# A change to a kernel

A Trainium2 kernel in raw Bass. Each change is traced through the code before it is run; then its result is given, and at the end why.

## The inputs

From the reference program:

~~~python
D_MODEL = 1024
BATCH = 1
SEQ = 512
DEPTH = 1
CTX_LEN = 256
GRID_W = 64
HEAD_DIM = 128
N_HEADS_GDN = 4
N_HEADS_RET = 4
W_GDN = N_HEADS_GDN * HEAD_DIM
W_RET = N_HEADS_RET * HEAD_DIM
MIX_WIDTH = W_GDN + W_RET
IN_COLS = 4 * W_GDN + 4 * N_HEADS_GDN + 4 * W_RET
CONV_K = 5
CHUNK = 64
D_FF = ((8 * D_MODEL + 3 * 256 - 1) // (3 * 256)) * 256
ROPE_THETA = 10000.0
ROPE_SEQ_PAIRS = 16
ROPE_ROW_PAIRS = 24
ROPE_COL_PAIRS = 24
HALF = HEAD_DIM // 2
NORM_EPS = 1e-6
DEPTH_2 = 2
D_CONV = D_MODEL
CONV_GROUPS = 8
SHORT_CONV_K = 3
D_RNN = D_MODEL
RNN_HEADS = 4
RNN_HEAD_DIM = D_RNN // RNN_HEADS
RNN_CONV_K = 4
LRU_C = 8.0
N_BRANCH = 2
D_FF_2 = 2816
D_IN = 3 * D_CONV + 2 * D_RNN + N_BRANCH * D_MODEL
SPLITS = (D_CONV, 2 * D_CONV, 3 * D_CONV, 3 * D_CONV + D_RNN, 3 * D_CONV + 2 * D_RNN)
ALPHA = (2.0 * DEPTH_2) ** 0.25
BETA = (8.0 * DEPTH_2) ** -0.25
LN_EPS = 1e-5
_drawn_inputs = setup_inputs
def setup_inputs(seed=0):
    out = dict(first_inputs(seed))
    for name, value in second_inputs(seed + 1).items():
        if name != "x":
            out[name + "_2"] = value
    return out
def setup_inputs(seed=0):
    import zlib
    import numpy as np
    out = dict(_drawn_inputs(seed))
    spreads = {}
    factors = {'gdn_norm_g': 3.252,
     'ret_norm_g': 2.932,
     'b_merge_2': 4.31,
     'rc_b_2': 3.503,
     'rg_b_2': 6.706}
    for name, (base, spread) in spreads.items():
        noise = np.random.default_rng([zlib.crc32(name.encode()), seed]).standard_normal(out[name].shape)
        drawn = base * np.exp(spread * noise) if base else spread * noise
        out[name] = jnp.asarray(drawn.astype(out[name].dtype))
    for name, factor in factors.items():
        out[name] = (out[name] * factor).astype(out[name].dtype)
    return out
~~~

## The kernel

This version passes the check below. Parts that the changes do not touch are left out, as marked.

~~~python
from contextlib import ExitStack, contextmanager
import numpy as np
import concourse.bass as bass
from concourse import mybir
F32 = mybir.dt.float32
F32R = mybir.dt.float32r
U8 = mybir.dt.uint8
ALU = mybir.AluOpType
ACT = mybir.ActivationFunctionType
P = 128
D = 1024
KT = D // P
CTX, LAT = 256, 512
TOK = CTX + LAT
H = 4
NC = TOK // P
NCC = CTX // P
FF = 2816
FT = FF // P
LAYERS = 2
GRID_W, ROPE_THETA = 64, 10000.0
SEQ_PAIRS, ROW_PAIRS, COL_PAIRS = 16, 24, 24
EPS, LN_EPS = 1e-6, 1e-5
ALPHA = (2.0 * LAYERS) ** 0.25
LRU_C = 8.0
HSCALE = float(P) ** -0.5
TILES = 8
SLOTS, RAW = 4, 2
N_PROJ = 7 * H + 1 + H
PARTS = 6
N_HEAD = N_PROJ + PARTS * KT
N_B1 = N_HEAD + KT + 2 * FT + FT
N_LAYER = 2 * 3 * FT + 3 * KT + 5 * H + 4 * KT + KT
N_CHUNKS = N_B1 + LAYERS * N_LAYER
N_STREAM = N_CHUNKS + SLOTS
assert N_LAYER % SLOTS == 0
ADA_M = PARTS * KT
_o = 0
def _cols(n):
    global _o
    _o += n
    return _o - n
C_COND, C_ADAB, C_GMIX, C_GFFN = _cols(2 * KT), _cols(ADA_M), _cols(KT), _cols(KT)
C_CONV, C_GDNG, C_RETG, C_FING = _cols(12 * 5), _cols(1), _cols(1), _cols(KT)
C_DTB, C_ALOG, C_RETL = _cols(8), _cols(8), _cols(8)
C_UP, C_DOWN = _cols(1), _cols(1)
C_LAY = _o
L_SC, L_RC, L_RCB, L_RGB, L_BM, L_LNG, L_LNB, L_AP, L_C8, L_N8 = 0, 24, 56, 64, 80, 96, 120, 144, 152, 160
L_W = 168
C_W = C_LAY + LAYERS * L_W
LAYER_STEPS = 157
DOWN = (4, 5, 6, 7, 0, 1, 2, 3)
N_SP = NC * 8 + 8 + LAYERS * KT
class Tally:
    def __init__(self, start=0):
        self.base, self.k = start, 0
    def up(self, n=1):
        self.k += n
        return self.base + self.k
    @property
    def now(self):
        return self.base + self.k
@contextmanager
def rounds(engine, count, *pers):
    starts = [(t.base, t.k) for t, _ in pers]
    with engine.Fori(0, count) as i:
        for t, n in pers:
            t.base, t.k = i * n + (t.base + t.k), 0
        yield i
        for t, n in pers:
            assert t.k == n, (t.k, n)
    for (t, n), (base, k) in zip(pers, starts):
        t.base, t.k = base, k + count * n
def f32(ap):
    return ap.bitcast(F32)
def build(nc, x_in, stream, params, consts, masks, rope, out, upto=99):
    ctx = ExitStack()
    with ctx:
        base = 16512
        KB = 1024
        def at(name, off, shape, dt=F32):
            return nc.alloc_sbuf_tensor_at(name, shape, dt, offset=base + off)
# ... lines 83 to 89 left out
        xin = at("xin", 48 * KB, [P, KT, TOK])
# ... lines 91 to 95 left out
        rkT = at("rkT", 88 * KB, [P, H, TOK])
        rvtok = at("rvtok", 100 * KB, [P, NC, H * P])
        zs = at("zs", 112 * KB, [P, H, LAT])
        rgs = at("rgs", 120 * KB, [P, H, LAT])
        rope_sb = at("rope_sb", 112 * KB, [P, 2 * TOK + 2 * LAT])
        lmask = at("lmask", 128 * KB, [P, 14, P], U8)
        masks_in = at("masks_in", 40 * KB, [P, 14 * P])
        cst1 = at("cst1", 130 * KB, [P, 3, P])
        Dsum = at("Dsum", 132 * KB, [P, H, P])
        tok = at("tok", 134 * KB, [P, 10, NC * 8])
        XO = 136 * KB
        X = at("X", XO, [P, KT, LAT])
        big = [at(f"big{i}", XO + i * 3104, [P, 776]) for i in range(5)]
        WO = XO + 16 * KB
# ... lines 110 to 112 left out
        MO = WO + 40 * KB
# ... lines 114 to 127 left out
        tmp = [at(f"tmp{i}", to + i * 2 * KB, [P, LAT]) for i in range(4)]
# ... lines 129 to 134 left out
        MT = 96 * KB
        mt = [at(f"mt{i}", MT + i * 2080, [P, LAT + 3]) for i in range(15)]
        sg = at("sg", 128 * KB, [P, 2, LAT])
        ps = [ctx.enter_context(nc.psum_tensor(f"ps{i}", [P, 512], F32)) for i in range(8)]
        pair = lambda j: (acts[:, j, 0, :], acts[:, j, 1, :])
        def sem(name):
            return ctx.enter_context(nc.semaphore(name))
# ... lines 142 to 144 left out
        s_act = sem("act")
        s_arow = sem("arow")
        s_acol = sem("acol")
        s_part = sem("part")
        s_ath = sem("ath")
        s_aux_done = sem("aux_done")
        s_aux_in = sem("aux_in")
        s_aux_read = sem("aux_read")
        s_beta = sem("beta")
        s_cdone = sem("cdone")
        s_cs = sem("cs")
        s_csil = sem("csil")
        s_cst = sem("cst")
# ... lines 158 to 192 left out
        s_kg = [sem(f"kg{d}") for d in range(2)]
        s_kv = [sem(f"kv{d}") for d in range(2)]
        s_lg = sem("lg")
        s_lo = sem("lo")
        s_m2 = sem("m2")
        s_merge = sem("merge")
        s_mg = sem("mg")
        s_mh = sem("mh")
        s_mlo = sem("mlo")
        s_msq = sem("msq")
        s_na = [sem(f"na{d}") for d in range(2)]
        s_nwT = [sem(f"nwT{d}") for d in range(2)]
        s_out = sem("out")
# ... lines 206 to 216 left out
        s_rm4 = sem("rm4")
# ... lines 218 to 220 left out
        s_rope = sem("rope")
# ... lines 222 to 226 left out
        s_sil = sem("sil")
# ... lines 228 to 234 left out
        s_sum = sem("sum")
# ... lines 236 to 248 left out
        s_xin = sem("xin")
# ... lines 250 to 255 left out
        s_yaf = sem("yaf")
        s_yah = sem("yah")
        s_yb = sem("yb")
        s_ybh = sem("ybh")
        s_yf = sem("yf")
        s_yh = sem("yh")
        items = [(kind, h) for kind in ("k", "v", "rk", "rq", "q", "z", "rg") for h in range(H)] + [("ab", 0)]
        WHOLE, CONV, NORMED, ROPED = ("k", "v", "rk", "ab"), ("k", "v", "q"), ("k", "q"), ("rk", "rq")
        count = lambda kinds: [sum(k in kinds for k, _ in items[:i + 1]) for i in range(len(items))]
        n_aux, n_c, n_conv = count(NORMED + ROPED), count(CONV + ROPED), count(CONV)
        n_last_rope = max(i for i, (k, _) in enumerate(items) if k in ROPED)
        pbuf = lambda j: big[j % 2]
        cbuf = lambda j: big[2 + j % 2]
        n_ada = [0 if i // 4 + 2 >= PARTS else (3, 3, 2, 0)[i % 4] for i in range(len(items))]
        turned = [(kind, c) for kind in ("k", "v", "rk") for c in range(NC)]
        order = (list(range(NC)), list(range(NCC))[::-1] + list(range(NCC, NC))[::-1])
        mats = tmp[3][:, :].rearrange("p (a n) -> p a n", a=4)
        gates = ((tmp[0][:, :], tmp[1][:, :]), (sg[:, 0, :], sg[:, 1, :]))
        block = ctx.enter_context(nc.Block())
        @block.sync
        def _(sp):
            sp.dma_start(prm[:, :], params).then_inc(s_prm, 16)
            def load_chunk(n, slot):
                sp.dma_start(raw[:, slot, :, :].rearrange("p k n -> p (k n)"),
                             stream[bass.ds(n, 1), :, :].rearrange("a p n -> (a p) n")).then_inc(s_raw[slot], 16)
            load_chunk(0, 0)
            load_chunk(1, 1)
            sp.dma_start(ident[:, :], consts[:, 0:P]).then_inc(s_cst, 16)
            sp.dma_start(ones[:, :], consts[:, P:2 * P]).then_inc(s_cst, 16)
            sp.dma_start(cst1[:, :, :].rearrange("p a n -> p (a n)"), consts[:, 2 * P:5 * P]).then_inc(s_cst, 16)
            sp.dma_start(masks_in[:, :], masks).then_inc(s_cst, 16)
            sp.dma_start(tmp[3][:, :], consts[:, 5 * P:9 * P]).then_inc(s_rm4, 16)
            sp.dma_start(rope_sb[:, :], rope).then_inc(s_rope, 16)
            split = Tally()
            body = (N_STREAM - RAW) // RAW
            with rounds(sp, body, (split, RAW)) as i:
                for s in range(RAW):
                    sp.wait_ge(s_lo, split.up())
                    load_chunk(i * RAW + RAW + s, s)
            for n in range(RAW + body * RAW, N_STREAM):
                sp.wait_ge(s_lo, split.up())
                load_chunk(n, n % RAW)
        @block.gpsimd
        def _(pool):
            hi = Tally()
            def low_part(slot):
                pool.wait_ge(s_hi, hi.up())
                nc.gpsimd.tensor_tensor(w_lo[:, slot, :, :], raw[:, slot % RAW, :, :],
                                        f32(w_hi[:, slot, :, :]), ALU.subtract).then_inc(s_lo, 1)
            with rounds(pool, N_STREAM // SLOTS, (hi, SLOTS)):
                for slot in range(SLOTS):
                    low_part(slot)
            for slot in range(N_STREAM % SLOTS):
                low_part(slot)
        @block.tensor
        def _(pe):
# ... lines 312 to 314 left out
            def chunk(outs, ready=None):
                s = slot[0] % SLOTS
                slot[0] += 1
                pe.wait_ge(s_hi, n_hi.up())
                for k in range(TILES):
                    if ready:
                        ready(k)
                    for o, xh, xl, start, stop in outs(k):
                        mm(o, w_hi[:, s, k, :], xh, start=start, stop=False, skip_group_check=True)
                        mm(o, w_hi[:, s, k, :], xl, start=False, stop=False, skip_group_check=True)
                pe.wait_ge(s_lo, n_lo.up())
                for k in range(TILES):
                    for o, xh, xl, start, stop in outs(k):
                        last = mm(o, w_lo[:, s, k, :], xh, start=False, stop=stop, skip_group_check=True)
                last.then_inc(s_done, 1)
            def part_chunk(k, banks):
                sl = slot[0] % SLOTS
                slot[0] += 1
                pe.wait_ge(s_hi, n_hi.up())
                pe.wait_ge(s_lo, n_lo.up())
                ch, cl = (cpart[:, a, 2 * k:2 * k + 2] for a in range(2))
                for half in range(2):
                    o = ps[banks[half]][0:2, :]
                    wh, wl = (w[:, sl, 4 * half:4 * half + 4, :].rearrange("p a n -> p (a n)") for w in (w_hi, w_lo))
                    mm(o, ch, wh, start=(k == 0), stop=False, skip_group_check=True)
                    mm(o, cl, wh, start=False, stop=False, skip_group_check=True)
                    last = mm(o, ch, wl, start=False, stop=(k == KT - 1), skip_group_check=True)
                last.then_inc(s_done, 1)
            def turn_part(part, bank):
                pe.wait_ge(s_arow, part + 1)
                for m in range(KT):
                    last = nc.tensor.transpose(ps[bank][:, 2 * m:2 * m + 2], arow[0:2, m * P:(m + 1) * P],
                                               ident[0:2, 0:2])
                last.then_inc(s_acol, 1)
            pe.wait_ge(s_csil, 3)
            for k in range(KT):
                part_chunk(k, (0, 1))
            for k in range(2):
                part_chunk(k, (2, 3))
            pe.wait_ge(s_cst, 64)
            pe.wait_ge(s_acc, 1)
            mm(ps[4][:, 0:CTX], ones[:, :], big[2][:, 0:CTX], start=True, stop=True)
            mm(ps[5][:, :], ones[:, :], big[2][:, CTX:TOK], start=True, stop=True).then_inc(s_ss, 1)
            turn_part(0, 6)
            for k in range(2, KT):
                part_chunk(k, (2, 3))
            turn_part(1, 7)
            part_k = 2 * KT
            for i, (kind, h) in enumerate(items + [(None, 0)] * 2):
                if kind:
                    if i >= 2:
                        pe.wait_ge(s_pread, i - 1)
                    L, C = ps[2 * (i % 2)], ps[2 * (i % 2) + 1]
                    s = slice(CTX, TOK)
                    def outs(k, whole=kind in WHOLE):
                        r = [(L[:, :], h1[:, k, 0, CTX:TOK], h1[:, k, 1, CTX:TOK], k == 0, k == KT - 1)]
                        if whole:
                            r.append((C[:, 0:CTX], h1[:, k, 0, 0:CTX], h1[:, k, 1, 0:CTX], k == 0, k == KT - 1))
                        return r
                    chunk(outs, ready=(lambda k: pe.wait_ge(s_h1, k + 1)) if i == 0 else None)
                    for _ in range(n_ada[i]):
                        if part_k % KT == 0:
                            pe.wait_ge(s_part, part_k // KT)
                        part_chunk(part_k % KT, (6, 7))
                        part_k += 1
                    if i % 4 == 3 and i // 4 + 2 < PARTS:
                        turn_part(i // 4 + 2, 6)
                if i >= 2:
                    kind, h = items[i - 2]
                    j = i - 2
                    if kind in NORMED + ROPED:
                        pe.wait_ge(s_aux_in, n_aux[j])
                        if n_aux[j] >= 2:
                            pe.wait_ge(s_aux_read, n_aux[j] - 1)
                        w = ones[:, :] if kind in NORMED else cst1[:, 2, :]
                        src = cbuf(j) if kind in NORMED else pbuf(j)
                        if kind == "k":
                            mm(ps[5][:, 0:CTX], w, src[:, 0:CTX], start=True, stop=True)
# ... lines 393 to 399 left out
                    if kind == "ab":
                        pe.wait_ge(s_pread, j + 1)
                        pe.wait_ge(s_part, PARTS)
                        for c in range(NC):
                            last = nc.tensor.transpose(ps[6][:, 16 * c:16 * c + 16],
                                                       pbuf(j)[0:16, c * P:(c + 1) * P], ident[0:16, 0:16])
                        last.then_inc(s_abt, 1)
            pe.wait_ge(s_pread, len(items))
            pe.wait_ge(s_aux_read, n_aux[len(items) - 1])
            for q in range(H):
                sl = slot[0] % SLOTS
                slot[0] += 1
                pe.wait_ge(s_hi, n_hi.up())
                pe.wait_ge(s_lo, n_lo.up())
                for t in range(NC):
                    for kk in range(2):
# ... lines 416 to 427 left out
            mm(ps[7][:, 192:240], ones[:, :], g, start=True, stop=True).then_inc(s_cum, 1)
            pe.wait_ge(s_fin, n_aux[-1])
            pe.wait_ge(s_sil, 12)
            for j, (src, c) in enumerate(turned):
# ... lines 432 to 439 left out
                last.then_inc(s_turn, 1)
            pe.wait_ge(s_turned, len(turned))
            if upto < 2:
                return
# ... lines 444 to 481 left out
            for s in range(NC):
                both = [(d, order[d][s], 4 * d, gt[d]) for d in range(2)]
                for d, c, b, t in both:
                    cs = slice(c * P, (c + 1) * P)
                    U = cst1[:, d, :]
# ... lines 487 to 583 left out
            def x_outs(bank, wait=None):
                return lambda k: [(bank[:, :], *pair(k), k == 0, k == KT - 1)]
# ... lines 586 to 590 left out
                def tile(j, k):
                    xh, xl = pair(first + k)
                    o, s = ps[banks[j]][:, :], slots[j]
                    mm(o, w_hi[:, s, k, :], xh, start=(k == 0), stop=False, skip_group_check=True)
                    mm(o, w_hi[:, s, k, :], xl, start=False, stop=False, skip_group_check=True)
                    return mm(o, w_lo[:, s, k, :], xh, start=False, stop=(k == KT - 1), skip_group_check=True)
# ... lines 597 to 606 left out
            def x_ready():
                pe.wait_ge(s_xlo, n_x.up())
# ... lines 609 to 658 left out
                def product(i, m):
                    for j, s in enumerate(slots):
                        hh, hl = pair(8 + FT - 2 + j)
                        mm(ps[m][:, :], w_hi[:, s, m, :], hh, start=False, stop=False, skip_group_check=True)
                        mm(ps[m][:, :], w_hi[:, s, m, :], hl, start=False, stop=False, skip_group_check=True)
                        last = mm(ps[m][:, :], w_lo[:, s, m, :], hh, start=False, stop=(j == 1),
                                  skip_group_check=True)
                    if i < KT - 1:
                        last.then_inc(s_out, 1)
                    else:
                        last.then_inc(s_done, 2)
                normed(seq, product, mean)
            n_y = Tally()
            def product(i, m):
                if i == 0:
                    opening(DOWN[:4], lambda: pe.wait_ge(s_y, n_y.up()))
                elif i >= SLOTS:
                    chunk(x_outs(ps[m]))
# ... lines 677 to 685 left out
            with rounds(pe, LAYERS, *tallies):
# ... lines 687 to 705 left out
                    def gate_outs(t):
                        g, m, k = t // 4, (t // 2) % 2, t % 2
                        return [(ps[4 + 2 * g + m][:, :], *pair(32 + k), k == 0, k == 1)]
# ... lines 709 to 729 left out
                def product(i, m):
                    if i == 0:
                        opening((0, 1, 2, 3), lambda: pe.wait_ge(s_mlo, n_mix["mlo"].up()), first=24)
                    elif i >= SLOTS:
                        chunk(lambda k: [(ps[m][:, :], *pair(24 + k), k == 0, k == KT - 1)])
# ... lines 735 to 737 left out
        def _(act):
            A = nc.scalar.activation
            step = Tally()
            def link(ins):
                ins.then_inc(s_act, 1)
                act.wait_ge(s_act, step.up())
            slot = [0]
            loaded, used = [Tally(), Tally()], Tally()
            def hi_part():
                s = slot[0] % SLOTS
                slot[0] += 1
                act.wait_ge(s_raw[s % RAW], loaded[s % RAW].up(16))
                A(w_hi[:, s, :, :], raw[:, s % RAW, :, :], ACT.Copy).then_inc(s_hi, 1)
            def done():
                act.wait_ge(s_done, used.up())
                hi_part()
            chunks = lambda n: ((used, n), (loaded[0], 8 * n), (loaded[1], 8 * n))
            act.dma_start(xin[:, :, :], x_in).then_inc(s_xin, 16)
            act.wait_ge(s_prm, 16)
            A(csil[:, :], prm[:, C_COND:C_COND + 2 * KT], ACT.Silu).then_inc(s_csil, 1)
            act.wait_ge(s_csil, 1)
            A(cpart[:, 0, :], csil[:, :], ACT.Copy).then_inc(s_csil, 1)
            for _ in range(SLOTS):
                hi_part()
            act.wait_ge(s_xin, 16)
            for k in range(KT):
                if k >= 2:
                    act.wait_ge(s_sqadd, k - 1)
                A(big[k % 2][:, 0:TOK], xin[:, k, :], ACT.Square).then_inc(s_sq, 1)
                done()
            act.wait_ge(s_ss, 1)
# ... lines 769 to 777 left out
            for i in range(n + 2):
                if i < n:
                    kind, h = items[i]
                    L, C = ps[2 * (i % 2)], ps[2 * (i % 2) + 1]
                    done()
                    if kind in CONV + ROPED + ("ab",):
                        b = pbuf(i)
                        if i >= 2:
                            act.wait_ge(s_cdone, n_c[i - 2])
                        if i >= 2 and items[i - 2][0] in ROPED:
                            act.wait_ge(s_aux_done, n_aux[i - 2])
                    if kind in CONV:
                        off, o2 = (2, CTX + 6) if kind != "q" else (2, 2)
                        if i < 2 or (kind == "q" and h < 2):
                            z = epsc[:, 2:4]
                            A(b[:, 0:2], z, ACT.Copy)
                            if kind != "q":
                                A(b[:, CTX + 2:CTX + 4], z, ACT.Copy)
                                A(b[:, CTX + 4:CTX + 6], z, ACT.Copy)
                                A(b[:, TOK + 6:TOK + 8], z, ACT.Copy)
# ... lines 798 to 802 left out
                    elif kind in ROPED:
                        if kind == "rk":
                            A(b[:, 0:CTX], C[:, 0:CTX], ACT.Copy)
                            link(A(b[:, CTX:TOK], L[:, :], ACT.Copy))
                        else:
                            link(A(b[:, 0:LAT], L[:, :], ACT.Copy))
                        act.sem_inc(s_pread, 1)
                        act.sem_inc(s_aux_in, 1)
                    elif kind == "ab":
                        A(b[0:16, 0:CTX], C[0:16, 0:CTX], ACT.Copy)
                        A(b[0:16, CTX:TOK], L[0:16, :], ACT.Copy).then_inc(s_pread, 1)
                    else:
                        if kind == "z" and h == 0:
                            act.wait_ge(s_fin, n_aux[n_last_rope])
                        A((zs if kind == "z" else rgs)[:, h, :], L[:, :], ACT.Silu).then_inc(s_pread, 1)
                    for _ in range(n_ada[i]):
                        done()
                j = i - 1
                if 0 <= j < n and items[j][0] in CONV:
                    kind, h = items[j]
                    act.wait_ge(s_cdone, n_c[j])
                    dst, c = {"k": kT, "q": qT, "v": vfm}[kind], cbuf(j)
                    segs = [(slice(0, LAT), slice(0, LAT))] if kind == "q" else \
                        [(slice(0, CTX), slice(0, CTX)), (slice(CTX, TOK), slice(CTX + 4, TOK + 4))]
                    for a, b in segs:
                        last = A(dst[:, h, a], c[:, b], ACT.Silu)
                    last.then_inc(s_sil, 1)
                    if kind in NORMED:
                        act.wait_ge(s_sil, n_conv[j])
                        for a, b in segs:
                            last = A(c[:, b], dst[:, h, a], ACT.Square)
                        last.then_inc(s_aux_in, 1)
                j = i - 2
                if 0 <= j < n and items[j][0] in NORMED:
                    kind, h = items[j]
                    act.wait_ge(s_aux_done, n_aux[j])
                    if n_aux[j] > 1:
                        act.wait_ge(s_fin, n_aux[j] - 1)
                    r = big[4]
                    if kind == "k":
# ... lines 843 to 862 left out
            A(zeta[:, H:2 * H], lgc[:, H:2 * H], ACT.Exp, scale=prm[:, C_UP:C_UP + 1])
            act.wait_ge(s_rm4, 16)
            for d in range(2):
                for h in range(H):
# ... lines 867 to 876 left out
            A(tok[:, 6, :], ps[7][:, 192:240], ACT.Exp).then_inc(s_eG, 1)
            act.wait_ge(s_turned, len(turned))
            if upto < 2:
                return
# ... lines 881 to 969 left out
            def ffn():
                with rounds(act, FT // 2, *chunks(4), (prod, 2)) as i:
                    for j in range(2):
                        done()
                        A(tmp[0][:, :], ps[2 * j][:, :], ACT.Silu).then_inc(s_silu, 1)
                        done()
                        act.wait_ge(s_prod, 2 + prod.up())
                        A(acts[:, bass.ds(i * 2 + (8 + j), 1), 0, :], tmp[1][:, :], ACT.Copy).then_inc(s_hh, 1)
                with rounds(act, FT // SLOTS, *chunks(SLOTS)):
                    for _ in range(SLOTS):
                        done()
# ... lines 981 to 1000 left out
                def rows(h, j):
                    done()
                    A(mt[j][:, 3:LAT + 3], ps[j][:, :], ACT.Copy).then_inc(s_xr, 1)
                def split_rows():
                    for j in range(2):
                        act.wait_ge(s_xcf, xcf.up())
                        A(acts[:, 32 + j, 0, :], mt[2 + j][:, 0:LAT], ACT.Copy).then_inc(s_xch, 1)
                def split_h(h):
                    for j in range(2):
                        act.wait_ge(s_hg, hg.up())
                        A(acts[:, 16 + 2 * h + j, 0, :], mt[4 + j][:, 0:LAT], ACT.Copy).then_inc(s_ybh, 1)
                def roots():
                    act.wait_ge(s_m2, m2.up())
                    for j in range(2):
                        A(mt[8 + j][:, 0:LAT], mt[8 + j][:, 0:LAT], ACT.Sqrt).then_inc(s_root, 1)
# ... lines 1016 to 1064 left out
        def _(dve):
            V = nc.vector
            TT, TS, STT, CP = V.tensor_tensor, V.tensor_scalar, V.scalar_tensor_tensor, V.tensor_copy
            step = Tally()
            def link(ins):
                ins.then_inc(s_dve, 1)
                dve.wait_ge(s_dve, step.up())
# ... lines 1072 to 1082 left out
            for k in range(KT):
                dve.wait_ge(s_sq, k + 1)
                if k == 0:
                    CP(acc[:, 0:TOK], big[0][:, 0:TOK]).then_inc(s_sqadd, 1)
                else:
                    dve.wait_ge(s_sqadd, k)
                    TT(acc[:, 0:TOK], acc[:, 0:TOK], big[k % 2][:, 0:TOK], ALU.add).then_inc(s_sqadd, 1)
            dve.wait_ge(s_sqadd, KT)
            dve.sem_inc(s_acc, 1)
            dve.wait_ge(s_cst, 64)
            link(CP(lmask[:, :, :].rearrange("p a n -> p (a n)"), masks_in[:, :]))
            def part_rows(part, chunks, banks):
                dve.wait_ge(s_done, chunks)
                for half in range(2):
                    last = CP(arow[0:2, half * 512:(half + 1) * 512], ps[banks[half]][0:2, :])
                last.then_inc(s_arow, 1)
            def part_cols(part, bank):
                dve.wait_ge(s_acol, part + 1)
                m = slice(KT * part, KT * (part + 1))
                TT(mod[:, m, :], ps[bank][:, 0:2 * KT].rearrange("p (m v) -> p m v", v=2),
                   prm[:, C_ADAB + KT * part:C_ADAB + KT * (part + 1)].unsqueeze(2).to_broadcast([P, KT, 2]),
                   ALU.add).then_inc(s_part, 1)
                dve.wait_ge(s_part, part + 1)
# ... lines 1106 to 1129 left out
                    TT(h1[:, k - 1, 1, :], big[(k - 1) % 2][:, 0:TOK], f32(h1[:, k - 1, 0, :]),
                       ALU.subtract).then_inc(s_h1, 1)
            n, done_chunks = len(items), 2 * KT
            for i in range(n + 2):
                if i < n:
                    done_chunks += 1
                    turns = i % 4 == 3 and i // 4 + 2 < PARTS
                    if turns:
                        part_rows(i // 4 + 2, done_chunks - 1, (6, 7))
                    done_chunks += n_ada[i]
                if i < n and items[i][0] in CONV + ROPED:
                    kind, h = items[i]
                    dve.wait_ge(s_pread, i + 1)
                    b, c = pbuf(i), cbuf(i)
                    if i >= 2 and items[i - 2][0] in NORMED + ROPED:
                        dve.wait_ge(s_aux_done, n_aux[i - 2])
                    if kind in CONV:
                        if i >= 2 and items[i - 2][0] in CONV:
# ... lines 1148 to 1152 left out
                        for a in range(1, 5):
                            last = STT(c[:, 0:m], b[:, a:m + a], w[a], c[:, 0:m], ALU.mult, ALU.add)
                            if a < 4:
                                link(last)
                        last.then_inc(s_cdone, 1)
                    else:
                        if n_c[i] == 2 * H + 1:
                            dve.wait_ge(s_rope, 16)
                        dst, o, m = (rkT, 0, TOK) if kind == "rk" else (rqT, 2 * TOK, LAT)
                        TT(dst[:, h, :], b[:, 0:m], rope_sb[:, o:o + m], ALU.mult).then_inc(s_cdone, 1)
                if i < n and turns:
                    part_cols(i // 4 + 2, 6)
                    if i // 4 + 2 == 4:
                        STT(coef[:, 2, :], mod[:, 4 * KT:5 * KT, 0], 1.0, prm[:, C_GFFN:C_GFFN + KT], ALU.add, ALU.mult)
                j = i - 2
                if j >= 0 and n_aux[j] > 1 and items[j][0] in NORMED + ROPED:
                    dve.wait_ge(s_fin, n_aux[j] - 1)
                if j >= 0 and items[j][0] in NORMED:
                    kind, h = items[j]
                    dst, m = (kT, TOK) if kind == "k" else (qT, LAT)
                    dve.wait_ge(s_aux_read, n_aux[j])
                    link(V.reciprocal(big[4][:, 0:m], big[4][:, 0:m]))
                    TT(dst[:, h, :], dst[:, h, :], big[4][:, 0:m], ALU.mult).then_inc(s_fin, 1)
                if j >= 0 and items[j][0] in ROPED:
                    kind, h = items[j]
                    c = big[4]
                    dve.wait_ge(s_aux_done, n_aux[j])
                    if kind == "rk":
                        TT(c[:, 0:CTX], ps[5][:, 0:CTX], rope_sb[:, TOK:TOK + CTX], ALU.mult)
                        TT(c[:, CTX:TOK], ps[4][:, :], rope_sb[:, TOK + CTX:2 * TOK], ALU.mult).then_inc(s_aux_read, 1)
                        dst, m = rkT, TOK
                    else:
                        TT(c[:, 0:LAT], ps[4][:, :], rope_sb[:, 2 * TOK + LAT:], ALU.mult).then_inc(s_aux_read, 1)
                        dst, m = rqT, LAT
                    dve.wait_ge(s_aux_read, n_aux[j])
                    TT(dst[:, h, :], dst[:, h, :], c[:, 0:m], ALU.add).then_inc(s_fin, 1)
            dve.wait_ge(s_abt, 1)
# ... lines 1190 to 1224 left out
            for d in range(2):
                dve.wait_ge(s_dexp, d + 1)
                U = cst1[:, d, :].unsqueeze(1).to_broadcast([P, H, P])
# ... lines 1228 to 1241 left out
            def add_rows(s, d, c, dst, bank):
                o = dst[:, :, c * P - CTX:(c + 1) * P - CTX]
                p = bank[:, :].rearrange("p (h n) -> p h n", h=H)
                return CP(o, p) if s < NCC + (NC - NCC) // 2 else TT(o, o, p, ALU.add)
# ... lines 1246 to 1270 left out
            I = ident[:, :].unsqueeze(1).to_broadcast([P, H, P])
            bank = lambda b: ps[b][:, :].rearrange("p (h n) -> p h n", h=H)
            def merge(dst, d, rows, lev, src):
                m = lmask[:, lev + 7 * (d ^ rows), :].unsqueeze(1).to_broadcast([P, H, P])
                return V.copy_predicated(dst[:, :, :], m, src)
# ... lines 1276 to 1405 left out
            def chunk_ready(_):
                dve.wait_ge(s_done, done.up())
            def down_ready(i):
                if i < KT - 1:
                    dve.wait_ge(s_out, out_t.up())
                else:
                    dve.wait_ge(s_done, done.up())
# ... lines 1413 to 1425 left out
            def modulated(part):
                return lambda k: STT(X[:, k, :], ps[k][:, :], mod[:, KT * part + k, 0:1], X[:, k, :],
                                     ALU.mult, ALU.add)
# ... lines 1429 to 1444 left out
            def scaled_x():
                dve.wait_ge(s_xlo, xlo.now)
                for k in range(KT):
                    last = TS(X[:, k, :], X[:, k, :], ALPHA, None, ALU.mult)
                last.then_inc(s_dve, 1)
                step.up()
            def ln(j):
                c = lambda base: (lambda k: lay[:, base + KT * j + k:base + KT * j + k + 1])
                return dict(g=c(L_LNG), b=c(L_LNB))
            half = lambda k: STT(X[:, k, :], ps[k][:, :], 0.5, X[:, k, :], ALU.mult, ALU.add)
            whole = lambda k: TT(X[:, k, :], X[:, k, :], ps[k][:, :], ALU.add)
            with rounds(dve, LAYERS, *tallies) as l:
# ... lines 1457 to 1553 left out
                norm(DOWN, half, down_ready, **ln(2))
def program(nc, x_in, stream, params, consts, masks, rope, out):
    build(nc, x_in, stream, params, consts, masks, rope, out)
def _tiles(w):
    k, m = w.shape
    return w.reshape(k // P, P, m // P, P).transpose(2, 1, 0, 3).reshape(m // P, P, -1)
def _rows(w):
    return w.reshape(-1, P, w.shape[1])
def _feature_cols(v):
    return np.moveaxis(v.reshape(-1, P), 1, 0)
def _stream(a):
    out = np.zeros((N_STREAM, P, TILES * P), np.float32)
    at = [0]
    def put(chunks):
        n = len(chunks)
        out[at[0]:at[0] + n] = chunks
        at[0] += n
    def put_ffn(w1, w2):
        n = w1.shape[1] // 2
        put(np.stack([_tiles(w1[:, :n]), _tiles(w1[:, n:])], 1).reshape(2 * FT, P, -1))
        put(_rows(w2))
    parts = a["ada_w"][0].reshape(KT, P, PARTS, D).transpose(2, 0, 1, 3).reshape(PARTS * KT, P, D)
    put(parts[:2 * KT])
    parts = list(parts[2 * KT:])
    w = a["w_in"][0]
    W = H * P
    i = 0
    for c in (W, 2 * W, 4 * W + 16 + W, 4 * W + 16, 0, 3 * W, 4 * W + 16 + 3 * W):
        for tile in _tiles(w[:, c:c + W]):
            put(tile[None])
            n = (3, 3, 2, 0)[i % 4] if parts else 0
            if n:
                put(np.stack(parts[:n]))
                parts = parts[n:]
            i += 1
    gates = np.zeros((D, P), np.float32)
    gates[:, 0:16] = w[:, 4 * W:4 * W + 16]
    put(_tiles(gates))
    rv = w[:, 4 * W + 16 + 2 * W:4 * W + 16 + 3 * W]
    put(rv.reshape(4, 2, P, W).transpose(0, 2, 1, 3).reshape(4, P, -1))
    put(_tiles(a["w_out"][0])[list(DOWN)])
# ... lines 1595 to 1611 left out
def _params(a):
    p = np.zeros((P, C_W), np.float32)
    def put(at, v):
        p[:, at:at + v.shape[1]] = v
    put(C_COND, np.stack([_feature_cols(a["c"][0]), _feature_cols(a["c_ctx"])], 2).reshape(P, -1))
# ... lines 1617 to 1623 left out
    for at, name in ((C_DTB, "gdn_dt_bias"), (C_ALOG, "gdn_a_log"), (C_RETL, "ret_decay_logit")):
# ... lines 1625 to 1629 left out
        for at, name in ((L_SC, "sc_w_2"), (L_RC, "rc_w_2"), (L_RCB, "rc_b_2"), (L_RGB, "rg_b_2"),
                         (L_BM, "b_merge_2"), (L_LNG, "ln_g_2"), (L_LNB, "ln_b_2"), (L_AP, "a_param_2")):
            put(C_LAY + l * L_W + at, _feature_cols(a[name][l]))
    return p
def _constants():
    i = np.arange(P)
    U = (i[:, None] <= i[None, :]).astype(np.float32)
# ... lines 1637 to 1640 left out
    row = np.broadcast_to(i[None, :] + 1.0, (P, P)).astype(np.float32)
    consts = np.concatenate([np.eye(P, dtype=np.float32), np.ones((P, P), np.float32), U, U.T, rot,
                             row, row[:, ::-1], np.maximum(diff, 0), np.maximum(-diff, 0)], 1)
    masks = np.zeros((14, P, P), np.float32)
# ... lines 1645 to 1649 left out
    masks = masks.transpose(1, 0, 2).reshape(P, -1)
    def angles(pos, n):
        inv = np.float32(ROPE_THETA) ** (-np.arange(n, dtype=np.float32) / np.float32(n))
        return pos[:, None].astype(np.float32) * inv[None, :].astype(np.float32)
# ... lines 1654 to 1658 left out
    cos, sin = (np.tile(f(ang).T, (2, 1)).astype(np.float32) for f in (np.cos, np.sin))
    scale = np.float32(HSCALE)
    rope = np.concatenate([cos, sin, cos[:, CTX:] * scale, sin[:, CTX:] * scale], 1)
    return np.ascontiguousarray(consts), np.ascontiguousarray(masks), np.ascontiguousarray(rope)
def host_arrays(a):
    x = np.concatenate([a["ctx"][0], a["x"][0]], 0)
    consts, masks, rope = _constants()
    return {
        "x_in": np.ascontiguousarray(x.reshape(TOK, KT, P).transpose(2, 1, 0)),
        "stream": _stream(a),
        "params": _params(a),
        "consts": consts,
        "masks": masks,
        "rope": rope,
    }
def kernel(**inputs):
    import concourse.bacc as bacc
    from concourse.bass_utils import run_bass_kernel_spmd
    arrays = host_arrays({k: np.asarray(v) for k, v in inputs.items()})
    nc = bacc.Bacc("TRN2", target_bir_lowering=False, num_devices=1)
    args = [nc.dram_tensor(k, v.shape, mybir.dt.from_np(v.dtype), kind="ExternalInput").ap()
            for k, v in arrays.items()]
    args.append(nc.dram_tensor("out", (P, KT, LAT), F32, kind="ExternalOutput").ap())
    program(nc, *args)
    result = run_bass_kernel_spmd(nc, [arrays], core_ids=[0])
    out = np.asarray(result.results[0]["out"])
    return np.ascontiguousarray(out.transpose(2, 1, 0).reshape(1, LAT, D))
~~~

## The check

Each version is built for the chip and then run in the instruction-level simulator with its race detector on. The run must end, and the outputs must be finite and agree with the reference within bounds. A version can fail by a data race, a semaphore race, a deadlock, NaN or inf, wrong values, a read of memory that it has not written, or a refusal by the build. The simulator fills memory that was never written with NaN and refuses most reads of bytes that still belong to an earlier tile.

## Change 1, to the kernel above

~~~diff
--- before.py
+++ after.py
@@ -49,6 +49,12 @@
 L_W = 168
 C_W = C_LAY + LAYERS * L_W
 LAYER_STEPS = 157
+ITEMS = [(kind, h) for pair in (("k", "rk"), ("v", "rq"), ("q", "z"), ("rg",)) for h in range(H) for kind in pair]
+ITEMS += [("ab", 0)]
+BEHIND = (2, 1, 1, 1, 2, 1, 0)
+N_BEHIND = [BEHIND[i % 7] if i // 7 + 2 < PARTS else 0 for i in range(len(ITEMS))]
+TURNS = {i: i // 7 + 2 for i in range(len(ITEMS)) if i % 7 == 6 and i // 7 + 2 < PARTS}
+assert sum(N_BEHIND) == (PARTS - 2) * KT
 DOWN = (4, 5, 6, 7, 0, 1, 2, 3)
 N_SP = NC * 8 + 8 + LAYERS * KT
 class Tally:
@@ -99,7 +105,7 @@
         rgs = at("rgs", 120 * KB, [P, H, LAT])
         rope_sb = at("rope_sb", 112 * KB, [P, 2 * TOK + 2 * LAT])
         lmask = at("lmask", 128 * KB, [P, 14, P], U8)
-        masks_in = at("masks_in", 40 * KB, [P, 14 * P])
+        masks_in = at("masks_in", 100 * KB, [P, 14 * P])
         cst1 = at("cst1", 130 * KB, [P, 3, P])
         Dsum = at("Dsum", 132 * KB, [P, H, P])
         tok = at("tok", 134 * KB, [P, 10, NC * 8])
@@ -196,6 +202,7 @@
         s_lo = sem("lo")
         s_m2 = sem("m2")
         s_merge = sem("merge")
+        s_masks = sem("masks")
         s_mg = sem("mg")
         s_mh = sem("mh")
         s_mlo = sem("mlo")
@@ -259,14 +266,13 @@
         s_ybh = sem("ybh")
         s_yf = sem("yf")
         s_yh = sem("yh")
-        items = [(kind, h) for kind in ("k", "v", "rk", "rq", "q", "z", "rg") for h in range(H)] + [("ab", 0)]
+        items = ITEMS
         WHOLE, CONV, NORMED, ROPED = ("k", "v", "rk", "ab"), ("k", "v", "q"), ("k", "q"), ("rk", "rq")
         count = lambda kinds: [sum(k in kinds for k, _ in items[:i + 1]) for i in range(len(items))]
         n_aux, n_c, n_conv = count(NORMED + ROPED), count(CONV + ROPED), count(CONV)
         n_last_rope = max(i for i, (k, _) in enumerate(items) if k in ROPED)
         pbuf = lambda j: big[j % 2]
         cbuf = lambda j: big[2 + j % 2]
-        n_ada = [0 if i // 4 + 2 >= PARTS else (3, 3, 2, 0)[i % 4] for i in range(len(items))]
         turned = [(kind, c) for kind in ("k", "v", "rk") for c in range(NC)]
         order = (list(range(NC)), list(range(NCC))[::-1] + list(range(NCC, NC))[::-1])
         mats = tmp[3][:, :].rearrange("p (a n) -> p a n", a=4)
@@ -283,15 +289,17 @@
             sp.dma_start(ident[:, :], consts[:, 0:P]).then_inc(s_cst, 16)
             sp.dma_start(ones[:, :], consts[:, P:2 * P]).then_inc(s_cst, 16)
             sp.dma_start(cst1[:, :, :].rearrange("p a n -> p (a n)"), consts[:, 2 * P:5 * P]).then_inc(s_cst, 16)
-            sp.dma_start(masks_in[:, :], masks).then_inc(s_cst, 16)
-            sp.dma_start(tmp[3][:, :], consts[:, 5 * P:9 * P]).then_inc(s_rm4, 16)
-            sp.dma_start(rope_sb[:, :], rope).then_inc(s_rope, 16)
             split = Tally()
-            body = (N_STREAM - RAW) // RAW
-            with rounds(sp, body, (split, RAW)) as i:
-                for s in range(RAW):
-                    sp.wait_ge(s_lo, split.up())
-                    load_chunk(i * RAW + RAW + s, s)
+            body, early = (N_STREAM - RAW) // RAW, 2 * KT // RAW
+            for first, count in ((0, early), (early, body - early)):
+                if first:
+                    sp.dma_start(rope_sb[:, :], rope).then_inc(s_rope, 16)
+                    sp.dma_start(masks_in[:, :], masks).then_inc(s_masks, 16)
+                    sp.dma_start(tmp[3][:, :], consts[:, 5 * P:9 * P]).then_inc(s_rm4, 16)
+                with rounds(sp, count, (split, RAW)) as i:
+                    for s in range(RAW):
+                        sp.wait_ge(s_lo, split.up())
+                        load_chunk((i + first) * RAW + RAW + s, s)
             for n in range(RAW + body * RAW, N_STREAM):
                 sp.wait_ge(s_lo, split.up())
                 load_chunk(n, n % RAW)
@@ -351,7 +359,7 @@
                 part_chunk(k, (0, 1))
             for k in range(2):
                 part_chunk(k, (2, 3))
-            pe.wait_ge(s_cst, 64)
+            pe.wait_ge(s_cst, 48)
             pe.wait_ge(s_acc, 1)
             mm(ps[4][:, 0:CTX], ones[:, :], big[2][:, 0:CTX], start=True, stop=True)
             mm(ps[5][:, :], ones[:, :], big[2][:, CTX:TOK], start=True, stop=True).then_inc(s_ss, 1)
@@ -372,13 +380,13 @@
                             r.append((C[:, 0:CTX], h1[:, k, 0, 0:CTX], h1[:, k, 1, 0:CTX], k == 0, k == KT - 1))
                         return r
                     chunk(outs, ready=(lambda k: pe.wait_ge(s_h1, k + 1)) if i == 0 else None)
-                    for _ in range(n_ada[i]):
+                    for _ in range(N_BEHIND[i]):
                         if part_k % KT == 0:
                             pe.wait_ge(s_part, part_k // KT)
                         part_chunk(part_k % KT, (6, 7))
                         part_k += 1
-                    if i % 4 == 3 and i // 4 + 2 < PARTS:
-                        turn_part(i // 4 + 2, 6)
+                    if i in TURNS:
+                        turn_part(TURNS[i], 6)
                 if i >= 2:
                     kind, h = items[i - 2]
                     j = i - 2
@@ -752,14 +760,15 @@
                 act.wait_ge(s_done, used.up())
                 hi_part()
             chunks = lambda n: ((used, n), (loaded[0], 8 * n), (loaded[1], 8 * n))
-            act.dma_start(xin[:, :, :], x_in).then_inc(s_xin, 16)
             act.wait_ge(s_prm, 16)
             A(csil[:, :], prm[:, C_COND:C_COND + 2 * KT], ACT.Silu).then_inc(s_csil, 1)
             act.wait_ge(s_csil, 1)
             A(cpart[:, 0, :], csil[:, :], ACT.Copy).then_inc(s_csil, 1)
-            for _ in range(SLOTS):
+            for n in range(SLOTS):
                 hi_part()
-            act.wait_ge(s_xin, 16)
+                for k in (2 * n, 2 * n + 1):
+                    act.dma_start(xin[:, k, :], x_in[:, k, :]).then_inc(s_xin, 16)
+            act.wait_ge(s_xin, 16 * KT)
             for k in range(KT):
                 if k >= 2:
                     act.wait_ge(s_sqadd, k - 1)
@@ -788,7 +797,7 @@
                             act.wait_ge(s_aux_done, n_aux[i - 2])
                     if kind in CONV:
                         off, o2 = (2, CTX + 6) if kind != "q" else (2, 2)
-                        if i < 2 or (kind == "q" and h < 2):
+                        if i == 0 or (kind == "q" and h == 0):
                             z = epsc[:, 2:4]
                             A(b[:, 0:2], z, ACT.Copy)
                             if kind != "q":
@@ -815,7 +824,7 @@
                         if kind == "z" and h == 0:
                             act.wait_ge(s_fin, n_aux[n_last_rope])
                         A((zs if kind == "z" else rgs)[:, h, :], L[:, :], ACT.Silu).then_inc(s_pread, 1)
-                    for _ in range(n_ada[i]):
+                    for _ in range(N_BEHIND[i]):
                         done()
                 j = i - 1
                 if 0 <= j < n and items[j][0] in CONV:
@@ -1089,8 +1098,6 @@
                     TT(acc[:, 0:TOK], acc[:, 0:TOK], big[k % 2][:, 0:TOK], ALU.add).then_inc(s_sqadd, 1)
             dve.wait_ge(s_sqadd, KT)
             dve.sem_inc(s_acc, 1)
-            dve.wait_ge(s_cst, 64)
-            link(CP(lmask[:, :, :].rearrange("p a n -> p (a n)"), masks_in[:, :]))
             def part_rows(part, chunks, banks):
                 dve.wait_ge(s_done, chunks)
                 for half in range(2):
@@ -1133,10 +1140,9 @@
             for i in range(n + 2):
                 if i < n:
                     done_chunks += 1
-                    turns = i % 4 == 3 and i // 4 + 2 < PARTS
-                    if turns:
-                        part_rows(i // 4 + 2, done_chunks - 1, (6, 7))
-                    done_chunks += n_ada[i]
+                    if i in TURNS:
+                        part_rows(TURNS[i], done_chunks - 1, (6, 7))
+                    done_chunks += N_BEHIND[i]
                 if i < n and items[i][0] in CONV + ROPED:
                     kind, h = items[i]
                     dve.wait_ge(s_pread, i + 1)
@@ -1156,13 +1162,16 @@
                                 link(last)
                         last.then_inc(s_cdone, 1)
                     else:
-                        if n_c[i] == 2 * H + 1:
+                        if (kind, h) == ("rk", 0):
                             dve.wait_ge(s_rope, 16)
                         dst, o, m = (rkT, 0, TOK) if kind == "rk" else (rqT, 2 * TOK, LAT)
                         TT(dst[:, h, :], b[:, 0:m], rope_sb[:, o:o + m], ALU.mult).then_inc(s_cdone, 1)
-                if i < n and turns:
-                    part_cols(i // 4 + 2, 6)
-                    if i // 4 + 2 == 4:
+                if i == 3:
+                    dve.wait_ge(s_masks, 16)
+                    CP(lmask[:, :, :].rearrange("p a n -> p (a n)"), masks_in[:, :])
+                if i in TURNS:
+                    part_cols(TURNS[i], 6)
+                    if TURNS[i] == 4:
                         STT(coef[:, 2, :], mod[:, 4 * KT:5 * KT, 0], 1.0, prm[:, C_GFFN:C_GFFN + KT], ALU.add, ALU.mult)
                 j = i - 2
                 if j >= 0 and n_aux[j] > 1 and items[j][0] in NORMED + ROPED:
@@ -1577,15 +1586,13 @@
     parts = list(parts[2 * KT:])
     w = a["w_in"][0]
     W = H * P
-    i = 0
-    for c in (W, 2 * W, 4 * W + 16 + W, 4 * W + 16, 0, 3 * W, 4 * W + 16 + 3 * W):
-        for tile in _tiles(w[:, c:c + W]):
-            put(tile[None])
-            n = (3, 3, 2, 0)[i % 4] if parts else 0
-            if n:
-                put(np.stack(parts[:n]))
-                parts = parts[n:]
-            i += 1
+    column = {"q": 0, "k": W, "v": 2 * W, "z": 3 * W}
+    column |= {"rq": 4 * W + 16, "rk": 5 * W + 16, "rg": 7 * W + 16}
+    for (kind, h), n in zip(ITEMS[:-1], N_BEHIND):
+        c = column[kind] + h * P
+        put(_tiles(w[:, c:c + P]))
+        for _ in range(n):
+            put(parts.pop(0)[None])
     gates = np.zeros((D, P), np.float32)
     gates[:, 0:16] = w[:, 4 * W:4 * W + 16]
     put(_tiles(gates))
~~~

### Trace

**Step 1. The diff, hunk by hunk.**
- `ITEMS`, `BEHIND`, `N_BEHIND`, `TURNS`: interleaved order k0, rk0, k1, rk1, …, v0, rq0, …, q0, z0, …, rg0..3, ab.
- `masks_in` moves from 40 KB to 100 KB; new semaphore `s_masks`.
- `items = ITEMS`; `n_ada` goes.
- Sync queue: rope, masks and matrix loads move behind 8 loop rounds; the remaining rounds use `i + first`.
- PE: `s_cst` 48 instead of 64; `N_BEHIND` and `TURNS` drive `part_chunk` and `turn_part` (banks 6, 7).
- ACT: `xin` arrives in 8 DMAs on `s_xin`, waited at 128; pads are zeroed only at `i == 0` and q0.
- DVE: the mask copy moves to `i == 3`; part rows and columns follow `TURNS`; the rope wait is at rk0.
- Host `_stream` follows `ITEMS`.

**Step 2. Counts.** There are 8+8+8+4+1 = 29 items. `BEHIND` sums to 8 and is active for i < 28, so the total is 32 = (6-2)*8. `TURNS` is {6:2, 13:3, 20:4, 27:5}. At each of those items `N_BEHIND` is 0, and the preceding six items supply all 8 parts. `part_rows(TURNS[i], done_chunks - 1, ...)` therefore waits for exactly the chunks before item i. The host emits one tile and then n parts per item, in PE's order. `_tiles` of a 1024x128 slice gives shape (1, 128, 1024), and a popped part with `[None]` is (1, 128, 1024). These agree.

**Step 3. Sync loops.** `early` is 8. The first loop loads chunks 2..17 with waits 1..16. The second begins at (0+8)*2+2 = 18 with wait 17. The `rounds` helper carries the tally from k=16. Rope loading needs `s_lo` 16, which depends only on early chunks, so no cycle arises with DVE's wait for `s_rope` at i=1. The local `count` shadows the outer helper only inside this function.

**Step 4. Moved buffers.** `masks_in` is 14*128*4 = 7168 bytes at 100 KB, inside `rvtok` (100 to 112 KB). DVE copies it at i=3 after `s_masks` 16. The `rvtok` product begins after PE's `s_pread >= len(items)` and the last `s_aux_read`. The last aux item is q3 at i=22, and its `s_aux_read` precedes only later work; DVE's i=3 copy is already behind the in-order `s_cdone`/`s_aux_done` chain. `lmask` is first used much later. The `s_cst` count falls to three DMAs, 48, with the full total waited.

**Step 5. `xin`.** Eight DMAs share `s_xin`. The Trainium skill's DMA page warns that intermediate values are ambiguous when DMAs share a semaphore. The only wait is `16 * KT`, the full total, so all the data has landed.

**Step 6. Pads.** All k and v items have even i, hence `big[0]`, and item 0 zeroes its pads. Copies between them cover data columns only as far as printed (lines 798 to 802 are left out). z and rg never write `pbuf`, so q0's zeroing serves q1..q3 at i=18, 20, 22. ROPED items stay in `big[1]`.

**Step 7. Does z overwrite rope tables early?** `zs` at 112 KB overlaps `rope_sb`. z0 is i=17 and waits `s_fin >= n_aux[15]` = 12. PE issues aux for j=15 in its i=17 trip, after chunk 17 and one part chunk. The four-slot lead supplies those weights, so ACT's wait can be met.

**Step 8. Does `s_aux_in` still count in item order?** `n_aux` is k0=1, rk0=2, k1=3, rk1=4. PE waits `pe.wait_ge(s_aux_in, n_aux[j])`. The two producers on ACT stand at different places:
- ROPED: in trip i itself, `act.sem_inc(s_aux_in, 1)`.
- NORMED: one trip later, under `j = i - 1`, `last = A(c[:, b], dst[:, h, a], ACT.Square)` and `last.then_inc(s_aux_in, 1)`.

ACT by hand:
- i=0: k0 is copied to `big[0]`; no `s_aux_in`.
- i=1: rk0 is copied to `big[1]`, and `s_aux_in` becomes 1. One behind `done()` follows. Then, for j=0, Silu writes `kT`, Square writes `big[2]`, and `s_aux_in` becomes 2.
- i=2: k1, no increment. j=1 is rk0, not CONV.
- i=3: rk1 makes it 3, and only then does k1's Square make it 4.

In the old order an item k was followed by k or v, and q came after all rq, so this inversion never arose.

**Step 9. PE at i=2, j=0.** The wait is `s_aux_in >= 1`, which rk0's increment already meets. `n_aux[0]` is 1, so the `s_aux_read` wait is skipped. PE then issues `mm(ps[5][:, 0:CTX], w, src[:, 0:CTX], ...)` with src = `cbuf(0)` = `big[2]`, the buffer that ACT's Square is yet to write.

**Step 10. Does another wait order that read after the Square?** `s_pread >= 1` in trip 2 is item 0's. The weights: 16 part chunks, item 0 with 2 behind, item 1 with 1 behind make 21, so item 2 uses chunks 22 and 23. With four initial `hi_part` calls, chunk 22 follows the 18th `done()` and chunk 23 the 19th, taking one `done()` per chunk (part of the norm prologue is left out). Both lie in item 0's trip. `s_lo` derives from these same casts. `s_h1` is only for i=0. None follows j=0's Silu or Square in trip 1. ACT may be held at `act.wait_ge(s_cdone, n_c[j])` or in the Square while PE reads. PE being usually slower here is timing, not an edge.

**Step 11. Middle and last cases.** For k1, j=2, PE waits 3, met by rk1's copy; the extra `s_aux_read >= 2` belongs to rk0. For k2 and k3 the same holds at 5 and 7. For rk0 the wait 2 includes k0's Square, hence is safe. For q0 to q3 the neighbours are z, so the count is aligned again.

**Step 12. Is it a semaphore race instead?** Both increments come from ACT in one program order, with the rope one first after its `link` wait. The value 1 always comes from rk0. The wait is deterministic but names the wrong event, leaving Square's write and PE's read of `big[2]` unordered.

**Step 13. Forecast.** Stream order, turns, mask and rope loads hold. The fault met first is PE's read of `big[2]` for k0's sum of squares, unordered against ACT's Square and present on every schedule as a missing edge. Wrong values would be only a possible consequence. The race detector should report a data race on `big[2]`.

Verdict before the run: it fails with a data race (chance of passing: 4 in 100).

### Result

The version failed with a data race.

~~~text
RaceCondition: Single-core race (core 0)
READ(big2_76) without proper synchronization with prior op WRITE(big2_76) which is Activation instruction #64, but this READ is only synchronized with Activation instructions through #60.
Prior Instruction I-7944 : ACT Activation wait:S[sil]>=1 out=[dt.float32@big2_76_set:[[776, 128], [1, 256]]] in=[dt.float32@kT_58_set:[[3072, 128], [1, 256]], 0, 1, 0] func=ActivationFunctionType.Square 
Current Instruction I-593 :  PE Matmult wait:S[aux_in]>=1 out=[dt.float32@ps5_set:[[512, 128], [1, 256]]] in=[dt.float32@big2_76_set:[[776, 128], [1, 256]], dt.float32@ones_83_set:[[128, 128], [1, 128]]] start_tensor_calc=True stop_tensor_calc=True tile_size=(128, 128) tile_position=(0, 0) 
~~~

## Trying a fix

Steps 8 to 10 found this: Matmult I-593 waits `S[aux_in]>=1`, which rk0's copy meets, while Square I-7944 still owes `big2_76`; the read is synchronized through #60, not #64. PE must count a ROPED successor's earlier increment too, as k1, k2 and k3 need.

~~~diff
--- before.py
+++ after.py
@@ -392,5 +392,6 @@
                     j = i - 2
                     if kind in NORMED + ROPED:
-                        pe.wait_ge(s_aux_in, n_aux[j])
+                        ahead = int(kind in NORMED and items[j + 1][0] in ROPED)
+                        pe.wait_ge(s_aux_in, n_aux[j] + ahead)
                         if n_aux[j] >= 2:
                             pe.wait_ge(s_aux_read, n_aux[j] - 1)
~~~

The k items now wait for 2, 4, 6 and 8, each reached only by that item's Square; rk and q keep their counts. ACT reaches the Square one trip before PE needs it, with its weights already cast, so no cycle appears. A later ROPED copy waits for `s_aux_done` first, so its increment follows the wait. The remaining risk is a second fault in the interleaving, perhaps in left-out lines. Chance of passing: 83 in 100.

The patched version passed the check.

The run in the simulator found no race, no deadlock and no value out of bounds; the patched version was not run on a chip. The patch cures the fault: each raised wait is met by the item's own Square. It adds no needless order, since ACT does the rope copy before that Square anyway, and gives up no part of the change. `items[j + 1]` ties the count to this item order. A separate semaphore for each of the two kinds, with its own count, would be another way to mend it.

## Why change 1 failed

The rule comes from the code: a counting wait orders its waiter only behind the increments that bring the count to its value, so the count that PE waits for must be at least that item's place in ACT's order of increments.

Before the change it did: the k items' Squares were all counted before rk0, and the rope rows all before q0.

A chip would be exposed too. The Trainium skill's architecture page says engines run in parallel and synchronize only through semaphores, so PE could sum convolution values not yet replaced by squares. How often that would happen was not run.

The trace in hindsight. The forecast was right, and by the real cause. Steps 8 to 10 decided it, and they hold: the inverted increments, PE's wait of 1, and the search for another edge. Step 11's counts hold as well: waits of 1, 3, 5 and 7 for k0 to k3, each met by a rope row.

Step 10's placing of the casts in item 0's trip leans on the left-out norm prologue, and step 6 on left-out pad lines. The pass of the patched version, which keeps the new order, leaves the mask, rope, `xin` and pad doubts of steps 3 to 7 without a simulator failure; that says nothing about a chip.

To carry over. When work items are reordered and two kinds of producer share one counting semaphore, list the increments in the producer's new program order and check that the count each wait asks for still takes in the increment of the item it waits for, above all where one kind increments a trip later than the other.
